# A change to a kernel

A Trainium2 kernel in Tile. Each change is traced through the code before it is run; then its result is given, and at the end why.

## The inputs

From the reference program:

~~~python
D_MODEL = 1024
BATCH = 1
SEQ = 256
DEPTH = 2
GRID_W = 64
CTX_LEN = 256
N_MIXERS = 2
N_MOD = 6
NORM_EPS = 1e-6
POS_BASE = 10000.0
RNN_WIDTH = 1280
RNN_HEADS = 5
RNN_BLOCK = RNN_WIDTH // RNN_HEADS
CONV_WIDTH = 4
CONV_PAD_LEFT = 2
CONV_PAD_RIGHT = CONV_WIDTH - 1 - CONV_PAD_LEFT
LRU_C = 8.0
LAMBDA_MIN = 0.9
LAMBDA_MAX = 0.999
SGU_WIDTH = 2048
SGU_HEADS = 8
SGU_GROUP = SGU_WIDTH // SGU_HEADS
CHUNK = 128
N_EXPERTS = 64
TOP_K = 8
N_GROUPS = 8
TOPK_GROUPS = 4
EXPERTS_PER_GROUP = N_EXPERTS // N_GROUPS
EXPERT_FF = 256
SHARED_FF = 256
ROUTED_SCALE = 2.5
MOE_BLOCK = 128
kernel_name = 'hybrid_rglru_sgu_moe_dit'
_first_inputs = setup_inputs
_narrow_inputs = setup_inputs
~~~

The reference program's inputs, by name, type and shape:

~~~text
x: float32 [1, 256, 1024]
c: float32 [1, 1024]
ctx: float32 [1, 256, 1024]
c_ctx: float32 [1024]
ada_w: float32 [2, 1024, 6144]
ada_b: float32 [2, 6144]
mix_norm_g: float32 [2, 1024]
ffn_norm_g: float32 [2, 1024]
a_w_in: float32 [1, 1024, 2560]
a_conv_w: float32 [1, 4, 1280]
a_conv_b: float32 [1, 1280]
a_gate_r_w: float32 [1, 2, 5, 256, 256]
a_gate_r_b: float32 [1, 2, 1280]
a_gate_i_w: float32 [1, 2, 5, 256, 256]
a_gate_i_b: float32 [1, 2, 1280]
a_lambda: float32 [1, 2, 1280]
a_w_out: float32 [1, 1280, 1024]
b_w_in: float32 [1, 1024, 4096]
b_ln_g: float32 [1, 2048]
b_ln_b: float32 [1, 2048]
b_w_s: float32 [1, 8, 128, 128]
b_b_s: float32 [1, 8, 128]
b_w_out: float32 [1, 2048, 1024]
router_w: float32 [2, 1024, 64]
router_b: float32 [2, 64]
moe_w_gu: float32 [2, 64, 1024, 512]
moe_w_down: float32 [2, 64, 256, 1024]
shared_w_gu: float32 [2, 1024, 512]
shared_w_down: float32 [2, 256, 1024]
final_norm_g: float32 [1024]
~~~

## The kernel

This version passes the check below. Parts that the changes do not touch are left out, as marked.

~~~python
from collections import deque
from contextlib import ExitStack
import numpy as np
import concourse.bass as bass
import concourse.tile as tile
from concourse import mybir
from concourse.bass import ds
F32 = mybir.dt.float32
F32R = mybir.dt.float32r
BF = mybir.dt.bfloat16
I32 = mybir.dt.int32
AF = mybir.ActivationFunctionType
OP = mybir.AluOpType
P = 128
D = 1024
KD = 8
T = 256
# ... lines 18 to 35 left out
def make_plan():
    by = {}
    for r, u in enumerate(UNITS):
        by.setdefault(u, []).append(r)
    order = list(range(TOP))
    groups = []
    for kind in BATCHES:
        units = []
        for u in KINDS[kind]:
            r = by[u].pop(0)
            order.append(r)
# ... lines 47 to 54 left out
def spans(units):
    out = []
    i = 0
    while i < 4:
# ... lines 59 to 61 left out
        out.append((units[i][0], units[i][1], 32 * i, 32 * n))
        i += n
    return out
def runs(units):
    wide = spans(units)
    w = 128
    while any(n % w or o % w for _, _, o, n in wide):
# ... lines 69 to 72 left out
def batch_tiles():
    seen, out = set(), []
    for b in range(NG // 2):
        new = []
        for g in GROUPS[2 * b:2 * b + 2]:
            n = []
            for q, _ in g:
                if q not in seen:
                    seen.add(q)
                    n.append(q)
            new.append(n)
        top = [TOP_AT[b]] if b in TOP_AT else []
        if b == NG // 2 - 1:
            assert not top
            out.append([(p, q) for n in new for p in range(3) for q in n])
            continue
        out.append([(p, q) for n in (new[0], top, new[1]) for p in range(2) for q in n]
# ... lines 90 to 93 left out
def make_consts():
    parts = []
    def put(name, a):
        o = sum(p.shape[1] for p in parts)
        COLS[name] = (o, a.shape[1])
        parts.append(np.ascontiguousarray(a, dtype=np.float32))
    i = np.arange(P)
    put("ident", np.eye(P))
# ... lines 102 to 130 left out
def prep(i):
# ... lines 132 to 172 left out
    o["s_gu"] = g["shared_w_gu"].reshape(2, 2, 4, P, 512).transpose(0, 1, 3, 2, 4).reshape(2, 2, P, 2048)
    o["s_dn"] = g["shared_w_down"].reshape(2, 2, P, 2, 512).transpose(0, 2, 3, 1, 4).reshape(2, P, 2048)
    o = {k: np.ascontiguousarray(v) for k, v in o.items()}
# ... lines 176 to 183 stand in the diff
        self.loads, self.tiles, self.where = [], [], []
        self.slots = deque()
        self.freed, self.taken = set(), 0
        self.ready = {None}
        self.now, self.dma, self.due, self.since = 0.0, 0.0, [], {}
    def arrival(self, n):
        self.pump()
        return self.due[n] if n < len(self.due) else 1e9
    def grow(self, pool, name, n):
        self.slots.extend((pool, f"{name}{i}") for i in range(n))
        self.pump()
    def add(self, name, fn, need=None):
        self.loads.append((name, fn, need))
    def pump(self):
        while len(self.tiles) < len(self.loads) and self.slots:
            name, fn, need = self.loads[len(self.tiles)]
            if need not in self.ready:
                break
            w = self.slots.popleft()
            t = w[0].tile([P, 2048], F32, name=w[1])
            self.where.append(w)
            self.tiles.append(t)
            self.dma = max(self.dma, self.since.get(w, 0.0)) + LOAD
            self.due.append(self.dma + LATE)
            fn(t)
# ... lines 209 to 213 left out
    def tile(self, n):
        self.pump()
        assert n < len(self.tiles), (n, self.loads[n][0])
        return self.tiles[n]
    def free(self, n):
        self.freed.add(n)
        self.since[self.where[n]] = self.now
        self.slots.append(self.where[n])
# ... lines 222 to 226 left out
        rp = es.enter_context(tc.tile_pool(name="rp", bufs=1))
# ... lines 228 to 232 left out
def _body(nc, tc, a, pp, rp, ps, ps1, dr):
    V, S, G, PE = nc.vector, nc.scalar, nc.gpsimd, nc.tensor
    st = Stream(nc)
    def mm(out, lhsT, rhs, start, stop):
        PE.matmul(out, lhsT, rhs, start=start, stop=stop, skip_group_check=True)
    def mm3(out, wh, wl, xh, xl, start, stop):
        mm(out, wh, xh, start, False)
        mm(out, wh, xl, False, False)
        mm(out, wl, xh, False, stop)
    def bank(shape=(P, 512)):
        return ps.tile(list(shape), F32, name="b")
    def bcast_row(src, n, off=0):
        return bass.AP(tensor=src.tensor, offset=src.offset + off, ap=[[0, P], [1, n]])
    def w(name, ap, need=None, parts=None):
        def fn(t):
            if parts is None:
# ... lines 249 to 253 left out
        st.add(name, fn, need)
# ... lines 255 to 262 left out
    for h in range(5):
        for e in [x for p in zip("ACB", FILL[h]) for x in p]:
            if isinstance(e, str):
                plan0.append((e, h))
# ... lines 267 to 271 left out
    for kind, i in plan0[1:]:
        if kind == "A":
            w("a_in", a["a_in"][5 + i])
        elif kind == "B":
            w("gate", None, parts=[a["a_gr"][i], a["a_gi"][i]])
# ... lines 277 to 286 left out
    def moe_loads(l):
        tiles = [x for b in BATCH_TILES for x in b]
        for i, (part, q) in enumerate(tiles):
            halves = [slice(0, 1024), slice(1024, 2048)] if i >= len(tiles) - SPLIT else [slice(0, 2048)]
            def fn(t, q=q, part=part, l=l, halves=halves):
# ... lines 292 to 301 left out
            st.add(f"m{part}", fn, ("order", l))
# ... lines 303 to 337 left out
    C = {k: cst[:, o:o + n] for k, (o, n) in COLS.items()}
    ident = C["ident"]
# ... lines 340 to 348 left out
    for v in range(2):
        S.activation(out=stat[:, :, v], in_=ccs[:, v, :], func=AF.Silu)
# ... lines 351 to 364 left out
        S.activation(out=warm_t, in_=onesf[:, 0:1], func=func)
    ada_ps = {}
    def ada_mm(n, k, p):
        t = st.tile(n)
        for j in range(4):
            mm(p[32 * j:32 * j + 32, :], stat[:, k, :], t[:, 512 * j:512 * (j + 1)], k == 0, k == 7)
        st.free(n)
    def ada_done(l, c, p, tmp, name, bufs):
        r = tmp.tile([P, 512], F32, name=name, bufs=bufs)
        V.transpose(out=r, in_=p)
        r = r.rearrange("p (b r) -> p b r", b=16)
        V.tensor_tensor(out=mod[:, l, 2 * c:2 * c + 2, :], in0=r[:, :, 0].rearrange("p (v k) -> p v k", v=2),
                        in1=adab[:, l, 2 * c:2 * c + 2, :], op=OP.add)
    def ada_half(n, i, p):
        t = st.tile(n)
        for k in range(2):
            for j in range(4):
                mm(p[32 * j:32 * j + 32, :256], stat[:, 2 * i + k, :], t[:, 1024 * k + 256 * j:1024 * k + 256 * j + 256], i + k == 0, i + k == 4)
        st.free(n)
    def ada_quarter(n, i, p):
        t = st.tile(n)
        for k in range(4):
            for j in range(4):
                mm(p[32 * j:32 * j + 32, :P], stat[:, 4 * i + k, :], t[:, 512 * k + P * j:512 * k + P * j + P], i + k == 0, i + k == 4)
        st.free(n)
    def ada_quarter_done(b, p, tmp):
        r = tmp.tile([P, 512], F32, name="hf", bufs=4)[:, :P]
        V.transpose(out=r, in_=p[:, :P])
# ... lines 393 to 396 left out
    def ada_half_done(v, p, tmp, name, bufs):
        r = tmp.tile([P, 512], F32, name=name, bufs=bufs)[:, :256]
        V.transpose(out=r, in_=p[:, :256])
        V.tensor_tensor(out=mod[:, 1, v, :], in0=r.rearrange("p (b r) -> p b r", b=8)[:, :, 0], in1=adab[:, 1, v, :], op=OP.add)
    def ada_step(l, c, k, tmp):
        if k == 0:
            ada_ps[l, c] = bank() if (l, c) == (1, 1) else ps1.tile([P, 512], F32, name="s")
        ada_mm(st.reserve("ada"), k, ada_ps[l, c])
        if k == 7:
            ada_done(l, c, ada_ps[l, c], tmp, "hf", 4)
    def scale_of(out, sc, g):
        V.scalar_tensor_tensor(out=out, in0=sc, scalar=1.0, in1=g, op0=OP.add, op1=OP.mult)
    def rsqrt(m, n):
# ... lines 410 to 412 left out
        V.tensor_scalar(out=q.bitcast(I32), in0=m.bitcast(I32), scalar1=1, scalar2=None, op0=OP.logical_shift_right)
        V.tensor_scalar(out=h, in0=m, scalar1=-0.5, scalar2=None, op0=OP.mult)
        V.tensor_scalar(out=y.bitcast(I32), in0=q.bitcast(I32), scalar1=-1, scalar2=0x5F3759DF, op0=OP.mult, op1=OP.add)
        cols = [slice(i, i + 1) for i in range(n)]
        for _ in range(3):
# ... lines 418 to 424 left out
        V.reciprocal(out=q, in_=m)
        S.activation(out=y, in_=q, func=AF.Sqrt)
        V.scalar_tensor_tensor(out=m, in0=m, scalar=-0.5, in1=y, op0=OP.mult, op1=OP.mult)
        V.tensor_tensor(out=m, in0=m, in1=y, op=OP.mult)
        V.scalar_tensor_tensor(out=y, in0=m, scalar=1.5, in1=y, op0=OP.add, op1=OP.mult)
    def rstd_of(p, n, out, dg=None):
        m = pp.tile([P, n], F32, name=f"rs_m{n}")
        V.tensor_scalar(out=m, in0=p, scalar1=1.0 / D, scalar2=EPS, op0=OP.mult, op1=OP.add)
        y = pp.tile([P, n], F32, name=f"rq_y{n}")
        root(m, y, n)
        dg = rs_d if dg is None else dg
        nd = dg.shape[1]
        def spread():
            for i in range(n):
                V.tensor_scalar(out=dg[:, i % nd, :], in0=ident, scalar1=y[:, i:i + 1], scalar2=None, op0=OP.mult)
                mm(out[:, i * P:(i + 1) * P], onesf, dg[:, i % nd, :], i == 0, True)
        return y, spread
    def splitter(tmp, tiles, eng, bufs=4):
        out = []
        def get(q, last=None):
            while len(out) < min(q + 3, last or 4 * len(tiles)):
                i, c = divmod(len(out), 4)
                t = st.tile(tiles[i])[:, 512 * c:512 * c + 512]
                hi = tmp.tile([P, 512], F32R, name="wh", bufs=bufs)
                lo = tmp.tile([P, 512], F32R, name="wl", bufs=bufs)
                S.copy(out=hi, in_=t)
                eng(i, c).tensor_tensor(out=lo, in0=t, in1=hi.bitcast(F32), op=OP.subtract)
                out.append((hi, lo))
# ... lines 453 to 456 left out
    def cut(parts, c):
        return [x[:, c * P:c * P + P] for x in parts]
    class Tail:
        def __init__(self, tmp, l, gain, rw, name, bufs, per=2, some=6):
# ... lines 461 to 510 left out
    def mixer0(rx):
      with tc.tile_pool(name="m0", bufs=1) as mp, tc.tile_pool(name="m0t", bufs=2) as tp:
# ... lines 513 to 524 left out
        pe = tp.tile([P, 272], F32, name="T", bufs=2)
        cx = [tp.tile([P, 4, T], F32, name="I", bufs=2) for _ in range(2)]
# ... lines 527 to 537 left out
        for half, e in ((0, pe[:, :16].rearrange("p (k r) -> p k r", k=4).unsqueeze(3).to_broadcast([P, 4, 4, 64])),
                        (1, pe[:, 16:].rearrange("p (k c) -> p k c", k=4).unsqueeze(2).to_broadcast([P, 4, 4, 64]))):
# ... lines 540 to 544 left out
        for half in range(2):
# ... lines 546 to 556 left out
        _, spread = rstd_of(p[:, 0:4], 4, rsb, tp.tile([P, 4, P], F32, name="hf", bufs=4))
# ... lines 558 to 574 left out
        wq = splitter(tp, [2] + [base + i for i in users[1:]], split_eng)
# ... lines 576 to 594 left out
                f = tp.tile([P, 2, T], F32, name="hf", bufs=4)
# ... lines 596 to 629 left out
        held, done = deque(), []
# ... lines 631 to 656 left out
        def B(h, q):
            warm(AF.Exp)
            uc, us = ucs.pop(h)
            y = ys[h] = tp.tile([P, 2, T], F32, name="hf", bufs=4)
            for jt in range(2):
                ft = 2 * h + jt
                ta, te, ti = (tp.tile([P, 2, 512], F32, name=n, bufs=2) for n in ("T", "Tt", "I"))
                for g in range(2):
                    for d in range(2):
                        p = bank()
                        for k in range(2):
                            mm3(p, *cut(wq(q + 2 * jt + g), 2 * d + k), us[:, 0, k, :], us[:, 1, k, :], k == 0, k == 1)
                        S.activation(out=(ta, ti)[g][:, d, :], in_=p, func=AF.Tanh, scale=0.5, bias=(rb_, ib_)[g][:, d, ft:ft + 1])
                if jt:
                    wq(q + 5)
# ... lines 672 to 675 left out
                uv = uc[:, jt].rearrange("p s t -> p (s t)").unsqueeze(1).to_broadcast([P, 2, 512])
                V.scalar_tensor_tensor(out=te, in0=ta, scalar=1.0, in1=te, op0=OP.add, op1=OP.mult)
                V.tensor_scalar(out=ta, in0=te, scalar1=-1.0, scalar2=1.0, op0=OP.mult, op1=OP.add)
                V.scalar_tensor_tensor(out=te, in0=te, scalar=2.0, in1=te, op0=OP.subtract, op1=OP.mult)
                V.scalar_tensor_tensor(out=ti, in0=ti, scalar=1.0, in1=uv, op0=OP.add, op1=OP.mult)
                held.append((h, jt, y, ta, te, ti))
        def B_end(h, jt, y, ta, te, ti):
# ... lines 683 to 695 left out
            if jt:
                if h < 4:
                    done.append(h)
                else:
                    gated(h)
        def Cg(i, q):
            p = bank()
            for j in range(2):
                for k in range(8):
                    mm3(p[:, j * T:(j + 1) * T], *cut(wq(q + 2 * j + k // 4), k % 4), h0(0, k)[:, :T], h0(1, k)[:, :T], k == 0, k == 7)
            gs[i] = tp.tile([P, 2, T], F32, name="hf", bufs=4)
            S.activation(out=gs[i].rearrange("p f t -> p (f t)"), in_=p, func=AF.Gelu_apprx_tanh)
        ob = {}
        def release():
            if held:
                B_end(*held.popleft())
        def gated(h):
            yv, gv = ys.pop(h), gs.pop(h)
            hi, lo = (z[:, 2 * h:2 * h + 2, :] for z in (zh, zl))
            V.tensor_tensor(out=yv, in0=yv, in1=gv, op=OP.mult)
            (G if h < 4 else V).tensor_copy(out=hi, in_=yv)
            (G if h < 4 else V).tensor_tensor(out=lo, in0=yv, in1=hi.bitcast(F32), op=OP.subtract)
        def O(i, q):
            ob[i] = bank()
            if i == 0:
                release()
            for j in range(2):
                for f in range(8):
                    mm3(ob[i][:, j * T:(j + 1) * T], *cut(wq(q + 2 * j + f // 4), f % 4), zh[:, f, :], zl[:, f, :],
# ... lines 725 to 727 left out
        def Q(_, q):
            wq(q + 1)
            for i in range(4):
                for j in range(2):
                    for f in range(2):
                        mm3(ob[i][:, j * T:(j + 1) * T], *cut(wq(q + 2 * f + i // 2), 2 * i % 4 + j), zh[:, 8 + f, :], zl[:, 8 + f, :],
# ... lines 734 to 738 left out
        for i, (kind, j) in enumerate(plan0):
            if kind == "F":
                l, c, k = fillers[j]
                ada_step(l, c, k, tp)
                wq(4 * sum(u < i for u in users) + 1)
                continue
            if kind == "O" and j == 0:
                tail = Tail(tp, 0, mod[:, 0, 2, :], rw, "hf", 4)
# ... lines 747 to 755 left out
            n = st.reserve({"A": "a_in", "C": "a_in", "B": "gate", "O": "a_out", "Q": "a_out"}[kind])
            deque({"A": A, "B": B, "C": Cg, "O": O, "Q": Q}[kind](j, 4 * users.index(n - base)) or (), 0)
            if kind == "C":
# ... lines 759 to 761 left out
                if j == 3:
                    V.tensor_copy(out=identb, in_=ident)
# ... lines 764 to 769 left out
    def mixer1(tail):
      rsb = bank()
      _, spread = rstd_of(tail.ss, 2, rsb)
      warm(AF.Gelu_apprx_tanh)
      ada_p = bank()
      ada = [st.reserve("ada") for _ in range(4)]
      ada_half(ada[0], 0, ada_p)
      spread()
      for i in range(1, 4):
          ada_half(ada[i], i, ada_p)
      with tc.tile_pool(name="m1", bufs=1) as mp, tc.tile_pool(name="m1t", bufs=2) as tp:
        h1 = mp.tile([P, 2, 8, T], F32R, name="h1")
        s_ = mp.tile([P, 8], F32, name="s_")
        v = [mp.tile([P, 2, 512], F32, name="v", bufs=5) for _ in range(4)]
# ... lines 784 to 786 left out
        def low(k):
            V.scalar_tensor_tensor(out=h1[:, 1, k, :], in0=f[:, k, :], scalar=mod[:, 1, 0, k:k + 1],
                                   in1=h1[:, 0, k, :].bitcast(F32), op0=OP.add, op1=OP.subtract)
# ... lines 790 to 792 left out
        wq = splitter(tp, list(range(base, base + 24)), lambda i, c: G if i in (0, 8) else V)
        for k in range(8):
# ... lines 795 to 798 left out
            if 0 < k < 5:
                wq(k - 3)
        low(7)
        ada_half_done(4, ada_p, tp, "z", 4)
# ... lines 803 to 810 left out
        def proj(c, dst, after):
            pb = [bank(), bank()]
            for k in range(8):
                wts = wq(8 * c + k)
                for tt in range(2):
                    mm3(pb[tt], *(h1[:, x, k, tt * P:(tt + 1) * P] for x in range(2)), *wts, k == 0, k == 7)
            for tt in range(2):
                o = dst(c % 4, tt)
                S.activation(out=o, in_=pb[tt], func=AF.Gelu_apprx_tanh)
                after(tt, c % 4, o)
        rv = []
        def stats():
# ... lines 823 to 825 left out
            rv.append(rsqrt(vr, 2))
        rows = {}
        def ln_rows(c):
            rows[c] = [tp.tile([P, 512], F32, name="z", bufs=4) for _ in range(2)]
            for t, n in zip(rows[c], ("b_lg", "b_lb")):
                S.dma_start(t, bcast_row(a[n], 512, 512 * c))
        def ln_chunk(c):
            lg, lb = rows.pop(c)
            for tt in range(2):
                o = v[c][:, tt, :]
                V.tensor_scalar(out=o, in0=o, scalar1=mv[:, tt, 0:1], scalar2=rv[0][:, tt:tt + 1], op0=OP.subtract, op1=OP.mult)
                G.tensor_tensor(out=o, in0=o, in1=lg, op=OP.mult)
                G.tensor_tensor(out=o, in0=o, in1=lb, op=OP.add)
# ... lines 839 to 844 left out
        def proj_u(c):
            pb = [bank(), bank()]
            for k in range(8):
# ... lines 848 to 854 left out
                if (c, k) in GATE_AT:
                    b = GATE_AT.index((c, k))
                    gt.append(spatial(b))
                    if b < c:
                        gate(b)
# ... lines 860 to 862 left out
                wts = wq(8 * (4 + c) + k)
                for i in range(4):
                    mm3(pb[i // 2][:, T * (i % 2):T * (i % 2) + T], *cut(wts, i), h1[:, 0, k, :], h1[:, 1, k, :],
                        k == 0 and i % 2 == 0, k == 7)
            return pb
        def gelu(c, i, p):
            S.activation(out=u[:, 4 * c + 2 * i:4 * c + 2 * i + 2, :].rearrange("p f t -> p (f t)"), in_=p, func=AF.Gelu_apprx_tanh)
        def spatial(c):
            t = mp.tile([P, 4, T], F32, name="v", bufs=5)
            for i in range(2):
                p = bank()
                for j in range(2):
                    for tt in range(2):
                        mm(p[:, T * j + P * tt:T * j + P * tt + P], v[c][:, tt, P * (2 * i + j):P * (2 * i + j) + P], ws[:, 2 * c + i, :],
                           j == 0 and tt == 0, True)
                V.tensor_tensor(out=t[:, 2 * i:2 * i + 2, :].rearrange("p f (n q) -> p (f n) q", q=P),
                                in0=p.rearrange("p (n q) -> p n q", q=P),
                                in1=bs[:, 2 * c + i, :].unsqueeze(1).to_broadcast([P, 4, P]), op=OP.add)
            return t
        def gate(c):
            for i in range(2):
                t = gt[c][:, 2 * i:2 * i + 2, :]
                V.tensor_tensor(out=t, in0=t, in1=u[:, 4 * c + 2 * i:4 * c + 2 * i + 2, :], op=OP.mult)
        def split(c, i):
            if c not in zl:
                zl[c] = mp.tile([P, 4, T], F32R, name="v", bufs=5)
            t = gt[c][:, 2 * i:2 * i + 2, :]
            hi = zh(c)[:, 2 * i:2 * i + 2, :]
            S.copy(out=hi, in_=t)
            (G if c > 1 and i else V).tensor_tensor(out=zl[c][:, 2 * i:2 * i + 2, :], in0=t, in1=hi.bitcast(F32), op=OP.subtract)
        gt, zl, zs = [], {}, []
        def zh(c):
            if len(zs) <= min(c, 1):
                zs.append(mp.tile([P, 12 if c else 4, T], F32R, name="h1" if c else "z0"))
            return zs[0] if c == 0 else zs[1][:, 4 * c - 4:4 * c, :]
        for c in range(4):
            pu = proj_u(c)
            if c < 3:
                for i in range(2):
                    gelu(c, i, pu[i])
                if c < len(gt):
                    gate(c)
# ... lines 905 to 908 left out
        gate(3)
        wq(64)
        for c in range(2, 4):
            for i in range(2):
                split(c, i)
            wq(63 + c)
        tl = Tail(tp, 1, mod[:, 1, 2, :], rw, "z", 4)
        for dt in range(8):
            p = bank()
            for f in range(16):
                mm3(p[:, :T], *cut(wq(64 + 4 * dt + f // 4), f % 4), zh(f // 4)[:, f % 4, :], zl[f // 4][:, f % 4, :], f == 0, f == 15)
# ... lines 920 to 925 left out
    def moe(l, tail):
      rsb = bank()
      with tc.tile_pool(name=f"e{l}", bufs=1) as mp, tc.tile_pool(name=f"e{l}t", bufs=2) as tp:
        rb, s2 = later["rb"], later["s2"]
        hh = mp.tile([P, 8, T], F32R, name="hh")
        hl = mp.tile([P, 8, T], F32R, name="hl")
        def into_x(d, y):
            V.scalar_tensor_tensor(out=xT[:, d, :], in0=y, scalar=mod[:, l, 5, d:d + 1], in1=xT[:, d, :], op0=OP.mult, op1=OP.add)
        ups = deque()
# ... lines 935 to 943 stand in the diff
            while ups:
# ... lines 945 to 997 stand in the diff
        sgu = [st.reserve("s_gu") for _ in range(2)]
        if l == 0:
            ada = {k: st.reserve("ada") for k in range(LATE_FILL, 8)}
            ada_p = ada_ps[1, 1]
            for k in range(LATE_FILL, 8):
                ada_mm(ada[k], k, ada_p)
        else:
            ada = [st.reserve("ada") for _ in range(4)]
            ada_p = bank()
            for i in range(2):
                ada_half(ada[i], i, ada_p)
# ... lines 1009 to 1019 stand in the diff
        warm(AF.Silu)
        sc = mp.tile([P, 2, 64], F32, name="sc")
        for tt in range(2):
            V.scalar_tensor_tensor(out=sc[:, tt, :], in0=tail.rt[:, tt, :], scalar=rstd[:, tt:tt + 1], in1=tail.csh, op0=OP.mult, op1=OP.add)
        S.activation(out=sc, in_=sc, func=AF.Tanh, scale=0.5)
        spread()
# ... lines 1026 to 1032 stand in the diff
            G.tensor_tensor(out=hT[:, k, :], in0=xT[:, k, :], in1=rsc, op=OP.mult)
            S.activation(out=hT[:, k, :], in_=hT[:, k, :], func=AF.Identity, scale=s2[:, k:k + 1], bias=mod[:, l, 3, k:k + 1])
            S.copy(out=hh[:, k, :], in_=hT[:, k, :])
        def h_low(k):
            (G if k < 3 else V).tensor_tensor(out=hl[:, k, :], in0=hT[:, k, :], in1=hh[:, k, :].bitcast(F32), op=OP.subtract)
        for k in range(4):
            h_part(k)
            if k:
                h_low(k - 1)
        for k in range(4, 6):
# ... lines 1043 to 1049 stand in the diff
        gs = mp.tile([P, 2, 8], F32, name="gs")
        V.tensor_tensor(out=gs, in0=gm[:, :, :, 0], in1=gm[:, :, :, 1], op=OP.add)
        m8 = mp.tile([P, 2, 8], F32, name="m8")
        for tt in range(2):
# ... lines 1054 to 1058 left out
        V.tensor_scalar(out=kp, in0=kp, scalar1=-2e38, scalar2=-1e30, op0=OP.is_gt, op1=OP.mult)
        selv = sel.rearrange("p t (g e) -> p (t g) e", g=8)
        V.tensor_tensor(out=selv, in0=selv, in1=kp.rearrange("p t g -> p (t g)").unsqueeze(2).to_broadcast([P, 16, 8]), op=OP.add)
        m8b = mp.tile([P, 2, 8], F32, name="m8b")
        mk = mp.tile([P, 2, 64], F32, name="mk")
        for tt in range(2):
            V.max(out=m8b[:, tt, :], in_=sel[:, tt, :])
            V.match_replace(out=mk[:, tt, :], in_to_replace=m8b[:, tt, :], in_values=sel[:, tt, :], imm_value=-3e38)
        V.tensor_scalar(out=mk, in0=mk, scalar1=-2e38, scalar2=None, op0=OP.is_le)
# ... lines 1068 to 1074 stand in the diff
        for tt in range(2):
            mm(ncol, mb[:, tt].rearrange("p c e -> p (c e)"), onesb[:, 0:1], tt == 0, tt == 1)
        for tt in range(2):
            mm(nrow, onesb, mb[:, tt, 0, :], False, tt == 1)
# ... lines 1079 to 1085 stand in the diff
        V.tensor_scalar(out=kc, in0=ncol, scalar1=64.0, scalar2=C["kcol"], op0=OP.mult, op1=OP.add)
        kr = mp.tile([P, 64], F32, name="kr")
        V.scalar_tensor_tensor(out=kr, in0=nrow, scalar=64.0, in1=C["krow"], op0=OP.mult, op1=OP.add)
        junk = rs_d[:, 0, :]
        rank = mp.tile([P, 1], F32, name="rank")
        V.scalar_tensor_tensor(out=junk[:, :64], in0=kr, scalar=kc, in1=onesf[:, :64], op0=OP.is_gt, op1=OP.mult, accum_out=rank)
        pb = mp.tile([P, 128], F32, name="pb")
        V.scalar_tensor_tensor(out=pb, in0=C["rk"], scalar=rank, in1=C["blk"], op0=OP.is_equal, op1=OP.mult)
        po = bank()
        mm(po[0:1, 0:64], C["ecol"][0:64, :], pb[0:64, 0:64], True, True)
        order = mp.tile([1, 64], I32, name="order")
        V.tensor_scalar(out=order, in0=po[0:1, 0:64], scalar1=float(64 * l), scalar2=None, op0=OP.add)
        orders[l] = order
        st.ready.add(("order", l))
        st.now = st.dma = max(st.now, st.dma)
        st.pump()
        V.tensor_scalar(out=sc, in0=sc, scalar1=0.5, scalar2=0.5, op0=OP.mult, op1=OP.add)
        V.tensor_copy(out=nc_, in_=ncol)
        V.scalar_tensor_tensor(out=ag[:, :, 0:64], in0=pos, scalar=1.0, in1=mk, op0=OP.add, op1=OP.mult)
        for tt in range(2):
            V.scalar_tensor_tensor(out=ag[:, tt, 64:], in0=sc[:, tt, :], scalar=1.0, in1=mk[:, tt, :],
                                   op0=OP.mult, op1=OP.mult, accum_out=gsum[:, tt:tt + 1])
        V.reciprocal(out=gsum, in_=gsum)
        for tt in range(2):
            V.tensor_scalar(out=ag[:, tt, 64:], in0=ag[:, tt, 64:], scalar1=gsum[:, tt:tt + 1], scalar2=2.5, op0=OP.mult, op1=OP.mult)
        pt = bank()
        for tt in range(2):
            PE.transpose(pt[:, tt * P:(tt + 1) * P], ag[:, tt, :], ident)
        agt.append(mp.tile([P, T], F32, name="agt"))
        V.tensor_copy(out=agt[0], in_=pt[:, :T])
        for k in range(6, 8):
            h_part(k)
        for k in range(3, 8):
# ... lines 1119 to 1125 stand in the diff
        V.tensor_tensor(out=over, in0=nc_, in1=cape, op=OP.is_gt)
        up(0)
        p1, p2 = bank(), bank()
        mm(p1[:, :T], pb, agt[0], True, True)
        aqt = mp.tile([P, T], BF, name="aqt")
        V.tensor_copy(out=aqt, in_=p1[:, :T])
        for tt in range(2):
            mm(p2[:, tt * P:(tt + 1) * P], agt[0][:, tt * P:(tt + 1) * P], pb, tt == 0, True)
        agq = mp.tile([P, 2, 128], F32, name="agq")
        V.tensor_copy(out=agq, in_=p2[:, :T].rearrange("p (t q) -> p t q", t=2))
        up(4)
        pf = bank()
        mm(pf[0:1, 0:1], over[0:64, :], onesf[0:64, 0:1], True, True)
        flag = mp.tile([1, 1], I32, name="flag")
        V.tensor_copy(out=flag, in_=pf[0:1, 0:1])
        def overflow():
            fv = nc.values_load(flag[0:1, 0:1], min_val=0, max_val=64)
            with tc.If(fv > 0):
                pg = bank()
                mm(pg[0:64, :T], ident[:, 64:128], agt[0], True, True)
                lgt = tp.tile([P, T], F32, name="h", bufs=2)
                V.tensor_scalar(out=lgt[0:64, :], in0=agt[0][0:64, :], scalar1=cape[0:64, :], scalar2=None, op0=OP.is_gt)
                V.tensor_tensor(out=lgt[0:64, :], in0=lgt[0:64, :], in1=pg[0:64, :T], op=OP.mult)
                scr = dr.tile([64, T], F32, name=f"scr{l}")
                nc.sync.dma_start(scr, lgt[0:64, :])
                wo = tp.tile([P, 2048], F32, name="Y", bufs=2)
# ... lines 1152 to 1158 stand in the diff
                        for k in range(4):
                            for f in range(4):
                                mm(pq[f // 2][:, T * (f % 2):T * (f % 2) + T], wo[:, 512 * k + f * P:512 * k + f * P + P], hT[:, 4 * i + k, :],
                                   i + k + f % 2 == 0, i == 1 and k == 3)
                    pv = [p.rearrange("p (k t) -> p k t", k=2) for p in pq]
                    S.activation(out=fv, in_=pv[0], func=AF.Silu)
                    V.tensor_tensor(out=fv, in0=fv, in1=pv[1], op=OP.mult)
                    V.tensor_tensor(out=fv, in0=fv, in1=gr.unsqueeze(1).to_broadcast([P, 2, T]), op=OP.mult)
                    nc.sync.dma_start(wo, a["m_dn"][ds(r + 64 * l, 1)].rearrange("o p f -> (o p) f"))
                    for dt in range(8):
                        p = bank()
                        for k in range(2):
                            mm(p[:, :T], wo[:, 1024 * (dt // 4) + 512 * k + dt % 4 * P:1024 * (dt // 4) + 512 * k + dt % 4 * P + P], fv[:, k, :], k == 0, k == 1)
                        into_x(dt, p[:, :T])
        Ss, STs, xgs, gts = {}, {}, {}, {}
        def build_s(b):
            s = tp.tile([P, 2, 256], F32R, name="S", bufs=2)
            Ss[b] = s
            for i in range(2):
                for q, j, o, wd in spans(GROUPS[2 * b + i]):
                    for tt in range(2):
                        (G if b else V).tensor_scalar(out=s[:, tt, i * P + o:i * P + o + wd], in0=C["iota1"][:, j:j + wd],
                                        scalar1=agq[:, tt, q:q + 1], scalar2=None, op0=OP.is_equal)
        xt = mp.tile([P, 2, 2, D], F32R, name="xt")
        def gather(b, half):
            if half == 0:
                xgs[b] = tp.tile([P, 8, 256], F32, name="xg", bufs=1)
            xg, s = xgs[b], Ss[b]
            for d2 in range(2 * half, 2 * half + 2):
                p = bank()
                for i in range(2):
                    for n in range(4):
                        mm(p[:, 256 * i:256 * i + 256], xt[:, n // 2, n % 2, (2 * d2 + i) * P:(2 * d2 + i + 1) * P], s[:, n % 2, :], n == 0, n == 3)
                o = xg[:, 2 * d2:2 * d2 + 2, :].rearrange("p a s -> p (a s)")
                if d2 % 2:
                    S.copy(out=o, in_=p)
                else:
                    V.tensor_copy(out=o, in_=p)
        def slot_side(g):
            s = Ss[g // 2]
            p = bank()
# ... lines 1200 to 1213 stand in the diff
        last_use = {}
        for g, us in enumerate(GROUPS):
            for q, _ in us:
                last_use[q] = g
        hts, ys = {}, {}
        def take_batch(b):
            for part, q in BATCH_TILES[b]:
                wt.setdefault(q, [None] * 3)[part] = st.reserve(f"m{part}")
        gu = {}
        def gate_up(g, ks=range(8)):
            xg = xgs[g // 2]
            b0 = (g % 2) * P
            if 0 in ks:
                gu[g] = bank()
            p = gu[g]
            rr = runs(GROUPS[g])
            for k in ks:
                for q, j, o, wd in rr:
                    mm(p[o:o + wd, :], xg[:, k, b0 + o:b0 + o + wd], st.tile(wt[q][k // 4])[:, 512 * (k % 4):512 * (k % 4) + 512], k == 0, k == 7)
                if k % 4 == 3:
                    for q in sorted({u[0] for u in GROUPS[g]}):
                        if last_use[q] == g:
                            st.free(wt[q][k // 4])
# ... lines 1237 to 1239 left out
            S.activation(out=h, in_=p[:, :256], func=AF.Silu)
            V.tensor_tensor(out=h, in0=h, in1=p[:, 256:], op=OP.mult)
            hts[g] = h
        def flip(g):
            h = hts[g]
            p = bank()
            for k in range(2):
                PE.transpose(p[:, k * P:(k + 1) * P], h[:, k * P:(k + 1) * P], ident)
            o = tp.tile([P, 2, P], F32, name="ht", bufs=2)
            S.copy(out=o, in_=p[:, :256].rearrange("p (k s) -> p k s", k=2))
            hts[g] = o
        def down(g):
# ... lines 1252 to 1254 left out
            for c in range(2):
                p = bank()
                for k in range(2):
                    for q, j, o, wd in rr:
                        mm(p[o:o + wd, :], o_[:, k, o:o + wd], st.tile(wt[q][2])[:, 1024 * c + 512 * k:1024 * c + 512 * k + 512], k == 0, k == 1)
                hi = y[:, 0, 512 * c:512 * c + 512]
                S.activation(out=hi, in_=p, func=AF.Copy, scale=gts[g])
                V.scalar_tensor_tensor(out=y[:, 1, 512 * c:512 * c + 512], in0=p, scalar=gts[g], in1=hi.bitcast(F32),
                                       op0=OP.mult, op1=OP.subtract)
            ys[g] = y
            for q in sorted({u[0] for u in GROUPS[g]}):
                if last_use[q] == g:
                    st.free(wt[q][2])
        def scatter(b, tl=None):
            for d2 in range(4):
                p = bank()
                for i in range(2):
                    for n in range(4):
                        g = 2 * b + n // 2
                        mm(p[:, 256 * i:256 * i + 256], ys[g][:, n % 2, (2 * d2 + i) * P:(2 * d2 + i + 1) * P], STs[g], n == 0, n == 3)
# ... lines 1275 to 1281 left out
        def spend(what):
            st.now += COST[what]
        build_s(0)
        for tt in range(2):
            for half in range(2):
                p = bank()
                for k in range(4):
                    PE.transpose(p[:, k * P:(k + 1) * P], hT[:, 4 * half + k, tt * P:(tt + 1) * P], ident)
                hi = xt[:, 0, tt, 512 * half:512 * half + 512]
                S.copy(out=hi, in_=p)
                V.tensor_tensor(out=xt[:, 1, tt, 512 * half:512 * half + 512], in0=p, in1=hi.bitcast(F32), op=OP.subtract)
        up(4)
        gather(0, 0)
        gather(0, 1)
        spend("gather")
        spend("gather")
        overflow()
        for b in range(NB):
            if b + 1 < NB:
                build_s(b + 1)
# ... lines 1302 to 1308 stand in the diff
                for part in range(2):
                    until([wt[q][part] for q in qs])
                    gate_up(g, range(4 * part, 4 * part + 4))
                    spend("half")
                slot_side(g)
                spend("side")
                if i == 0 and b:
                    scatter(b - 1)
                    spend("scatter")
            def second(i):
                g = 2 * b + i
                flip(g)
                if b + 1 < NB:
                    gather(b + 1, i)
                    spend("gather")
                until([wt[q][2] for q in sorted({u[0] for u in GROUPS[g]})])
                down(g)
                spend("down")
            for step in (first, second) if b + 1 < NB else ():
                for i in range(2):
                    step(i)
# ... lines 1330 to 1333 left out
        up(len(ups))
        tl = Tail(tp, l, None, None, "xg", 1, 8, 2)
        warm(AF.Sqrt)
        scatter(NB - 1, tl)
# ... lines 1338 to 1343 left out
        pt = [bank() for _ in range(4)]
        def turn():
            for k in range(8):
                V.tensor_scalar(out=xo[:, k, :], in0=xT[:, k, :], scalar1=later["fing"][:, k:k + 1], scalar2=None, op0=OP.mult)
                for tt in range(2):
                    PE.transpose(pt[2 * tt + k // 4][:, k % 4 * P:k % 4 * P + P], xo[:, k, tt * P:(tt + 1) * P], ident)
# ... lines 1350 to 1378 left out
~~~

## The check

Each version is built for the chip and then run in the instruction-level simulator with its race detector on. The run must end, and the outputs must be finite and agree with the reference within bounds. A version can fail by a data race, a semaphore race, a deadlock, NaN or inf, wrong values, a read of memory that it has not written, or a refusal by the build. The simulator fills memory that was never written with NaN and refuses most reads of bytes that still belong to an earlier tile. Tile gives a tile its slot at its first write; tiles of one tag take their slots in the order in which the code first writes them, while other ready work may be reordered; a deadlock over slots is found when the kernel is built.

## Change 1, to the kernel above

~~~diff
--- before.py
+++ after.py
@@ -176,8 +176,9 @@
     o["pe"] = make_pe()
     o["cst"] = CONSTS
     return o
-LOAD, LATE = 2.94, -0.3
-COST = dict(step=1.3, down2=3.12, ready=1.44, half=3.65, side=1.0, scatter=3.5, flip=0.25, gather=2.19, down=3.72)
+LOAD, LATE = 2.6, -0.3
+COST = dict(step=1.46, down2=2.95, half=3.6, side=0.6, scatter=4.0, flip=0.25, gather=2.0, down=3.6)
+READY = 5.0
 class Stream:
     def __init__(self, nc):
         self.nc = nc
@@ -935,9 +936,11 @@
         def up(n):
             for _ in range(n):
                 if ups:
-                    fn, tile_, cost = ups.popleft()
+                    fn, tile_, cost, at = ups.popleft()
                     if tile_ is not None:
                         st.now = max(st.now, min(st.arrival(tile_), 1e8))
+                    if at:
+                        st.now = max(st.now, at[0])
                     fn()
                     st.now += cost
         def until(tiles):
@@ -945,53 +948,56 @@
                 t = max(st.arrival(n) for n in tiles)
                 if t <= st.now:
                     break
-                n = ups[0][1]
-                if t < 1e8 and n is not None and st.arrival(n) >= t:
+                _, n, _, at = ups[0]
+                if t < 1e8 and (n is not None and st.arrival(n) >= t or at and at[0] >= t):
                     break
                 up(1)
             st.now = max(st.now, max(st.arrival(n) for n in tiles))
         def lower(i, c):
             return V if c % 2 else G
-        def over_all(ns, eng=None):
+        def over_all(ns, gate=None, eng=None):
             wq = splitter(tp, ns, eng or lower, 3)
-            f, p = [], []
+            p, out, at = [], [], []
             def step(k, x):
                 if k + x == 0:
                     p.extend(ps1.tile([P, 512], F32, name="s") for _ in range(2))
+                if (k, x) == (7, 0) and gate is not None:
+                    p.append(bank())
+                    mm(p[2][:, :T], gate.to_broadcast([P, P]), agt[0], True, True)
                 wts = wq(k)
                 for j in range(2):
                     mm3(p[x][:, T * j:T * j + T], *cut(wts, 2 * x + j), hh[:, k, :], hl[:, k, :], k == 0 and j == 0, k == 7)
                 if k + x == 8:
-                    f.append(tp.tile([P, 512], F32, name="hf", bufs=2))
-                    S.activation(out=f[0], in_=p[0], func=AF.Silu)
-                    V.tensor_tensor(out=f[0], in0=f[0], in1=p[1], op=OP.mult)
-            ups.append((lambda: wq(-1), ns[0], 0.0))
-            ups.extend([(lambda k=k, x=x: step(k, x), ns[min(k + 2, 7) // 4], COST["step"] / 2) for k in range(8) for x in range(2)])
-            return f
-        def all_down(f, n, gate):
+                    finish()
+                    at.append(st.now + COST["step"] / 2 + READY)
+            def finish():
+                f = tp.tile([P, 512], F32, name="hf", bufs=1)
+                fv = f.rearrange("p (k t) -> p k t", k=2)
+                hi = tp.tile([P, 2, T], F32R, name="fh", bufs=2)
+                lo = tp.tile([P, 2, T], F32R, name="fl", bufs=2)
+                S.activation(out=f, in_=p[0], func=AF.Silu)
+                V.tensor_tensor(out=f, in0=f, in1=p[1], op=OP.mult)
+                if gate is not None:
+                    V.tensor_tensor(out=fv, in0=fv, in1=p[2][:, :T].unsqueeze(1).to_broadcast([P, 2, T]), op=OP.mult)
+                S.copy(out=hi, in_=fv)
+                V.tensor_tensor(out=lo, in0=fv, in1=hi.bitcast(F32), op=OP.subtract)
+                out.extend((hi, lo))
+            ups.append((lambda: wq(-1), ns[0], 0.0, None))
+            ups.extend([(lambda k=k, x=x: step(k, x), ns[min(k + 2, 7) // 4], COST["step"] / 2, None) for k in range(8) for x in range(2)])
+            return out, at
+        def all_down(f, n):
+            f, at = f
             wq = splitter(tp, [n], lower, 3)
-            hi, lo = [], []
-            def ready():
-                hi.append(tp.tile([P, 2, T], F32R, name="fh", bufs=1))
-                lo.append(tp.tile([P, 2, T], F32R, name="fl", bufs=1))
-                fv = f[0].rearrange("p (k t) -> p k t", k=2)
-                if gate is not None:
-                    p = bank()
-                    mm(p[:, :T], gate.to_broadcast([P, P]), agt[0], True, True)
-                    V.tensor_tensor(out=fv, in0=fv, in1=p[:, :T].unsqueeze(1).to_broadcast([P, 2, T]), op=OP.mult)
-                S.copy(out=hi[0], in_=fv)
-                V.tensor_tensor(out=lo[0], in0=fv, in1=hi[0].bitcast(F32), op=OP.subtract)
-                wq(-1)
             def step(c):
                 pb2 = [bank(), bank()]
                 for k in range(2):
                     wts = wq(2 * c + k)
                     for d in range(4):
-                        mm3(pb2[d // 2][:, T * (d % 2):T * (d % 2) + T], *cut(wts, d), hi[0][:, k, :], lo[0][:, k, :], k == 0 and d % 2 == 0, k == 1)
+                        mm3(pb2[d // 2][:, T * (d % 2):T * (d % 2) + T], *cut(wts, d), f[0][:, k, :], f[1][:, k, :], k == 0 and d % 2 == 0, k == 1)
                 for d in range(4):
                     into_x(4 * c + d, pb2[d // 2][:, T * (d % 2):T * (d % 2) + T])
-            ups.append((ready, n, COST["ready"]))
-            ups.extend([(lambda c=c: step(c), n, COST["down2"]) for c in range(2)])
+            ups.append((lambda: wq(-1), n, 0.0, None))
+            ups.extend([(lambda c=c: step(c), n, COST["down2"], at) for c in range(2)])
         agt = []
         st.dma = st.now
         st.due = [min(x, st.now) for x in st.due]
@@ -1009,11 +1015,11 @@
         ngu = [[st.reserve("n_gu") for _ in range(2)] for _ in range(NAT)]
         sdn = st.reserve("s_dn")
         ndn = [st.reserve("n_dn") for _ in range(NAT)]
-        prev = (over_all(sgu, lambda i, c: G if i == 0 and c < 2 else lower(i, c)), sdn, None)
+        prev = (over_all(sgu, eng=lambda i, c: G if i == 0 and c < 2 else lower(i, c)), sdn)
         for e in range(NAT):
-            f = over_all(ngu[e])
+            f = over_all(ngu[e], ident[:, 64 + e:65 + e])
             all_down(*prev)
-            prev = (f, ndn[e], ident[:, 64 + e:65 + e])
+            prev = (f, ndn[e])
         all_down(*prev)
         up(1)
         rstd, spread = rstd_of(tail.ss, 2, rsb)
@@ -1026,7 +1032,7 @@
         if l:
             for i in range(2, 4):
                 ada_half(ada[i], i, ada_p)
-        rsc = tp.tile([P, 512], F32, name="fl", bufs=1)[:, :T]
+        rsc = tp.tile([P, 512], F32, name="fl", bufs=2)[:, :T]
         S.copy(out=rsc, in_=rsb[:, :T])
         hT = tp.tile([P, 8, T], F32, name="Y", bufs=2)
         def h_part(k):
@@ -1043,7 +1049,7 @@
             h_part(k)
         sel = mp.tile([P, 2, 64], F32, name="sel")
         V.scalar_tensor_tensor(out=sel, in0=sc, scalar=0.5, in1=rb[:, l, :].unsqueeze(1).to_broadcast([P, 2, 64]), op0=OP.mult, op1=OP.add)
-        gm = mp.tile([P, 2, 8, 8], F32, name="gm")
+        gm = tp.tile([P, 2, P], F32, name="ht", bufs=2)[:, 0, :].rearrange("p (t g e) -> p t g e", t=2, g=8)
         for tt in range(2):
             for g in range(8):
                 V.max(out=gm[:, tt, g, :], in_=sel[:, tt, 8 * g:8 * g + 8])
@@ -1068,7 +1074,7 @@
         mb = mp.tile([P, 2, 2, 64], BF, name="mb")
         V.tensor_copy(out=mb, in_=mk.unsqueeze(2).to_broadcast([P, 2, 2, 64]))
         if l == 0:
-            ada_done(1, 1, ada_p, tp, "hf", 2)
+            ada_done(1, 1, ada_p, tp, "hf", 1)
         pc = bank()
         pos = pc[:, 0:128].rearrange("p (t e) -> p t e", t=2)
         nrow, ncol = pc[:, 128:192], pc[:, 192:193]
@@ -1079,7 +1085,7 @@
         mm(pos[:, 0, :], ltrib, mb[:, 0, 0, :], False, True)
         mm(pos[:, 1, :], ltrib, mb[:, 1, 0, :], False, False)
         mm(pos[:, 1, :], onesb, mb[:, 0, 0, :], False, True)
-        ag = tp.tile([P, 512], F32, name="fh", bufs=1)[:, :T].rearrange("p (t e) -> p t e", t=2)
+        ag = tp.tile([P, 512], F32, name="fh", bufs=2)[:, :T].rearrange("p (t e) -> p t e", t=2)
         gsum = mp.tile([P, 2], F32, name="gsum")
         nc_ = mp.tile([P, 1], F32, name="nc_")
         kc = mp.tile([P, 1], F32, name="kc")
@@ -1119,7 +1125,7 @@
             h_low(k)
         up(2)
         if l:
-            ada_half_done(5, ada_p, tp, "hf", 2)
+            ada_half_done(5, ada_p, tp, "hf", 1)
         cape = mp.tile([P, 1], F32, name="cape")
         V.scalar_tensor_tensor(out=junk[:, :64], in0=pb[:, :64], scalar=1.0, in1=C["cap"], op0=OP.mult, op1=OP.mult, accum_out=cape)
         over = mp.tile([P, 1], F32, name="over")
@@ -1152,7 +1158,7 @@
                 with tc.For_i(0, E, 1) as r:
                     gr = tp.tile([P, T], F32, name="h", bufs=2)
                     nc.sync.dma_start(gr, scr[ds(r, 1), :].to_broadcast([P, T]))
-                    fv = tp.tile([P, 512], F32, name="fl", bufs=1).rearrange("p (k t) -> p k t", k=2)
+                    fv = tp.tile([P, 512], F32, name="fl", bufs=2).rearrange("p (k t) -> p k t", k=2)
                     pq = [bank() for _ in range(2)]
                     for i in range(2):
                         nc.sync.dma_start(wo, a["m_gu"][ds(r + 64 * l, 1), i].rearrange("o p f -> (o p) f"))
@@ -1200,14 +1206,14 @@
             rr = runs(GROUPS[g])
             for q, j, o, wd in rr:
                 mm(p[o:o + wd, :T], identb[:, q:q + 1].to_broadcast([P, wd]), aqt, True, True)
-            sT = tp.tile([P, T], F32R, name="ST", bufs=4)
+            sT = tp.tile([P, T], F32R, name="ST", bufs=3)
             V.tensor_scalar(out=sT, in0=p[:, :T], scalar1=C["jcol"][:, g:g + 1], scalar2=None, op0=OP.is_equal)
             STs[g] = sT
             p = bank()
             for q, j, o, wd in rr:
                 for tt in range(2):
                     mm(p[o:o + wd, 0:1], s[:, tt, (g % 2) * P + o:(g % 2) * P + o + wd].bitcast(F32), agq[:, tt, 64 + q:65 + q], tt == 0, tt == 1)
-            gt = tp.tile([P, 1], F32, name="gt", bufs=6)
+            gt = tp.tile([P, 1], F32, name="gt", bufs=4)
             V.tensor_copy(out=gt, in_=p[:, 0:1])
             gts[g] = gt
         wt = {}
@@ -1302,7 +1308,7 @@
             take_batch(b)
             if b in TOP_AT:
                 q = TOP_AT[b]
-                all_down(over_all(wt[q][:2]), wt[q][2], pb[:, 64 + q:65 + q])
+                all_down(over_all(wt[q][:2], pb[:, 64 + q:65 + q]), wt[q][2])
             def first(i):
                 g = 2 * b + i
                 qs = sorted({u[0] for u in GROUPS[g]})
~~~

### Trace

1. The diff, hunk by hunk.
 - Constants: `LOAD`, `COST` get new values. `COST["ready"]` goes and `READY = 5.0` is new.
 - `up`, `until`: queue entries grow from 3 to 4 fields. The new field is `at`, a list or None.
 - `over_all`: gains `gate`. A PSUM bank `p[2]` is taken at step (7,0). `finish` makes `hf` (1 buffer) and `fh`/`fl` (2 buffers each).
 - `all_down`: loses `gate` and `ready`. It keeps a `wq(-1)` entry and two down steps that read `f[0]`, `f[1]`.
 - Callers of both functions.
 - `rsc`, `ag` and the overflow `fv`: buffer counts become 2.
 - `gm`: moves from its own `mp` tile to tag `ht`.
 - `ada_done`, `ada_half_done`: `hf` with 1 buffer.
 - `ST` 4 to 3, `gt` 6 to 4.

2. Constants. Does any printed line still read `COST["ready"]`? The only use was `ups.append((ready, n, COST["ready"]))`, which is removed. The printed `spend` keys gather, half, side, scatter and down all remain. Lines 1330 to 1333 are left out, but "ready" belonged to the removed function.

3. Tuple arity. `up` unpacks four fields. The producers are `(lambda: wq(-1), ns[0], 0.0, None)`, the sixteen steps ending in `None`, `(lambda: wq(-1), n, 0.0, None)`, and the two down steps ending in `at`: four each. In `until`, `n is not None and ... or at and at[0] >= t` yields False or None when `at` is None or empty.

4. Is `at[0]` ever read empty? `up` guards with `if at:`. The queue is FIFO and `over_all` is always queued before its own `all_down`. `finish()` and `at.append` run in step (7,1), so both `at` and `out` are filled by the time a down step is popped. `f, at = f` unpacks the pair `(out, at)` returned by `over_all`.

5. Arguments. The shared call uses `eng=lambda ...`, so gate is None. Natural experts pass `ident[:, 64 + e:65 + e]`, and top ones pass `pb[:, 64 + q:65 + q]`, both [128,1] broadcast to [128,128]. These are the same operands as the removed `ready` used. `all_down(*prev)` receives two items, matching `def all_down(f, n)`.

6. Does `agt[0]` exist when step (7,0) reads it? Entries popped before `agt.append(...)`: `up(1)` runs only the shared `wq(-1)`. The first gated (7,0) lies past 17 shared entries. After `agt` is filled come `up(2)`, `up(0)`, `up(4)`, `up(4)`, for 11 in total before `overflow()`. The matmul therefore follows `V.tensor_copy(out=agt[0], ...)`.

7. `finish` operands. `f` is 512 fp32 and `p[0]` is one bank. `f * p[1]` has one PSUM input, and `fv * p[2][:, :T]...to_broadcast([P,2,T])` has one as well, within the Trainium skill's rule of at most one PSUM tensor input for a VectorE instruction. `p[2]` was written on columns 0 to 255 with start true, and only those are read. `hi` and `lo` are written whole before the down steps read `f[0][:, k, :]`. Scaling by the gate before the split is the old arithmetic in the old order.

8. `hf` with one buffer. Users in this pool are `f`, whose four uses all lie inside `finish`, and the `r` of `ada_done` / `ada_half_done`, consumed in the same call. No two are needed at once. `ada_quarter_done` asks for 4 in whatever `tmp` it gets; its call is left out and unaltered.

9. `fh`/`fl` with two buffers. Order: finish(shared) takes buffer 0; finish(n0) takes buffer 1; down(shared) reads 0; finish(n1) needs buffer 0, whose last readers are earlier in code; down(n0) reads 1. At most two pairs are live. For a top expert the up half and the down half are adjacent in the queue, so one pair suffices after earlier ones.
 With the old count of 1 this order would have blocked, and the count was raised.
 Do `rsc` and `ag` collide? `rsc` is last read by `h_part(7)` and `ag` by the transposes, all before `up(2)`. The overflow `fv` comes after 11 pops, and the first finish is the 17th pop, so no pair is live across the conditional loop.

10. Bank `p[2]` held between (7,0) and (7,1). `until` may stop between them, after which `gate_up`, `slot_side` (2), `scatter` (4), `gather` and `down` take banks. Can it block? Those banks are each read out in the same function, except `gu[g]`, which spans one `until`. The release of `p[2]` needs matmuls into the `s` tiles, the splitter's tiles, and `finish`; none of them takes a new bank itself. The size of the bank pool is not printed. Held long at once are `p[2]` and one `gu`, plus up to two in an `all_down` step. `all_down` comes later in the queue than (7,1), so it never coexists with its predecessor's `p[2]`. The final four-bank `pt` comes after `up(len(ups))`.

11. Splitter tags `wh`, `wl`, 3 buffers. `wq(k)` produces up to k+3 pieces; piece k+2 reuses that of k-1, already read by step k-1. `wq(-1)` makes two. Middle case: after step 7 of one `over_all`, the next queue entry starts a new splitter when all eight pieces have been used. In `all_down`, c=0 asks for `wq(0)` and `wq(1)`, so 4 pieces; c=1 uses 2 and 3. Moving the prefetch out of `ready` leaves FIFO order.

12. `gm`. `ht` is [P,2,P], 1024 bytes; `[:, 0, :]` is 128 elements, and 2*8*8 = 128. `V.max` writes all 16 groups of 8; `gs` reads entries 0 and 1. The printed `flip` takes `ht` much later with the same count 2. Lines 1054 to 1058 are left out.

13. `ST` with three. First trip, b=0: ST0, ST1. b=1: `slot_side(2)` makes the third, then `scatter(0)` reads 0 and 1, then `slot_side(3)` reuses one. Middle b: 2b-2, 2b-1, 2b live, then scatter frees two. Last: `scatter(NB-1)` needs two. Three is exact, because in `first` the scatter precedes `first(1)`. The last batch's call lines are left out, but it must run `first(0)` before `first(1)` to keep the scatter order. `gt`: only `down(g)` reads it, two live of four.

14. Space. `fh` +2048, `fl` +2048, `hf` -2048, `ST` -1024, `gm` -512, two `gt` less: about +0.5 KiB per partition. The total cannot be formed from the printed lines.

15. New times change where queue entries fall. Could a step read a weight not loaded? In `until`, an unloaded target gives t = 1e9, so the queue is drained and frees slots. Front entries other than the current top expert's refer to tiles earlier in the load order. The new `at` break needs t < 1e8, so it cannot stop that drain.

16. Weighing. No fault is found. The riskiest new access is `p[2]`, a bank held across queue entries; it closes when `finish` in step (7,1) has read it. `fh`/`fl` reuse closes with `all_down(*prev)` queued before the next finish. Residual doubt is space (+0.5 KiB) and the unseen last-batch lines. The forecast is a pass.

Verdict before the run: it passes the check (chance of passing: 83 in 100).

### Result

The version passed the check. It also gave the right result on a Trainium2 chip.

## Why change 1 passed

A near version deadlocked:

~~~text
DeadlockException: Deadlock detected!
Tile fh_3288 (needed by I-3293, InstTensorCopy from kernel.py::982) is waiting for a slot of tag 'fh' (without tag= or offset=, a tile's tag is its name) of pool 'e0t' (bufs=1); all of that tag's slots are held by fh_3048.
Tile wr7_3325 (needed by I-3326, InstDMACopy from kernel.py::302) is waiting for a slot of tag 'wr7' (without tag= or offset=, a tile's tag is its name) of pool 'rp' (bufs=1); all of that tag's slots are held by wr7_2457.
If the tiles on a line above must be live at the same time, raise bufs= for their tag or give some of them another tag.
  line 1381, in kernel: with tile.TileContext(nc) as tc:
~~~

From that version to this one (the hunks that bear on the fault; 7 others are left out):

~~~diff
--- before.py
+++ after.py
@@ -972,12 +972,12 @@
                     at.append(st.now + COST["step"] / 2 + READY)
             def finish():
-                f = tp.tile([P, 512], F32, name="hf", bufs=2)
+                f = tp.tile([P, 512], F32, name="hf", bufs=1)
                 fv = f.rearrange("p (k t) -> p k t", k=2)
-                hi = tp.tile([P, 2, T], F32R, name="fh", bufs=1)
-                lo = tp.tile([P, 2, T], F32R, name="fl", bufs=1)
+                hi = tp.tile([P, 2, T], F32R, name="fh", bufs=2)
+                lo = tp.tile([P, 2, T], F32R, name="fl", bufs=2)
                 S.activation(out=f, in_=p[0], func=AF.Silu)
+                V.tensor_tensor(out=f, in0=f, in1=p[1], op=OP.mult)
                 if gate is not None:
                     V.tensor_tensor(out=fv, in0=fv, in1=p[2][:, :T].unsqueeze(1).to_broadcast([P, 2, T]), op=OP.mult)
-                V.tensor_tensor(out=f, in0=f, in1=p[1], op=OP.mult)
                 S.copy(out=hi, in_=fv)
                 V.tensor_tensor(out=lo, in0=fv, in1=hi.bitcast(F32), op=OP.subtract)
@@ -1086,5 +1086,5 @@
         mm(pos[:, 1, :], ltrib, mb[:, 1, 0, :], False, False)
         mm(pos[:, 1, :], onesb, mb[:, 0, 0, :], False, True)
-        ag = tp.tile([P, 512], F32, name="fh", bufs=1)[:, :T].rearrange("p (t e) -> p t e", t=2)
+        ag = tp.tile([P, 512], F32, name="fh", bufs=2)[:, :T].rearrange("p (t e) -> p t e", t=2)
         gsum = mp.tile([P, 2], F32, name="gsum")
         nc_ = mp.tile([P, 1], F32, name="nc_")
~~~

The fragile place is the life of `hi` and `lo`. `finish` now writes them inside `over_all`, while the caller runs `f = over_all(ngu[e], ...)` before `all_down(*prev)`. In written order that is finish(shared), finish(n0), down(shared), finish(n1), down(n0). Two pairs are live whenever the second finish runs, and by the third finish the down steps of the first pair have already been written. So `name="fh", bufs=2` and `name="fl", bufs=2` are exactly enough.

The near version had `bufs=1` for both tags, and no printed hunk changes its queue. Its message has a new `fh` tile in `e0t`, needed by an InstTensorCopy, waiting while `fh_3048` holds the only slot. Counted from the hunk header, line 982 is `S.copy(out=hi, in_=fv)`; it is likely n0's, against the shared expert's `hi`, whose remaining readers, `f[0][:, k, :]` in the down steps, are written later. The second line, `wr7` waiting for a slot of pool `rp`, is likely the weight stream caught in the same stall; the full cycle is not printed.

The kernel before the change lived with one buffer because `ready` made the pair just before its own down steps, and two `hf` buffers carried the results across.

The rule comes from the message: tiles live at the same time need that many slots.

The trace in hindsight. The forecast was right. Step 9 decided it: it ran the queue order, counted at most two live pairs and stated that a count of 1 would have blocked, which the near run confirms. Step 8 is false in one count: "`f`, whose four uses" holds for the shared expert only; a gated expert has five instructions on it (activation, two multiplies, copy, subtract). Its conclusion, one buffer is enough, stands. Step 3 is also inexact: with an empty `at` the expression gives the empty list, and it gives True wherever `st.arrival(n) >= t`; its point, that `at[0]` is not read then, stands. Step 13 inferred the last batch's order from left-out lines, and step 15's claim that the other front entries refer to earlier loads was not shown. The result settles the doubts about space and those unseen lines. Step 16 named the bank `p[2]` as riskiest; the near version broke on `fh` instead.

To carry over. When a tile's first write is moved earlier in a queue of deferred steps, write out the order of first writes and last reads across neighbouring queue items and compare the live count with `bufs` of that tag.
